# A change to a kernel

A Trainium2 kernel in raw Bass. Each change is traced through the code before it is run; then its result is given, and at the end why.

## The inputs

From the reference program:

~~~python
D_MODEL = 1024
BATCH = 1
SEQ = 1024
DEPTH = 2
DEC_BATCH = 8
DEC_SEQ = 4
PAST_LEN = 2048
PAGE_SIZE = 128
HEAD_DIM = 64
SSD_HEADS = 8
SSD_INNER = SSD_HEADS * HEAD_DIM
SSD_GROUPS = 2
SSD_STATE = 64
SSD_CONV_W = 4
SSD_CONV_DIM = SSD_INNER + 2 * SSD_GROUPS * SSD_STATE
SSD_CHUNK = 128
ATT_HEADS = 4
ATT_WIDTH = ATT_HEADS * HEAD_DIM
IDX_HEADS = 4
IDX_DIM = 64
TOPK_MAX = 256
Q_BLOCK = 128
ROPE_THETA = 10000.0
CC_GROUPS = 4
CC_WIDTH = CC_GROUPS * HEAD_DIM
CC_CONV_W = 31
MIX_WIDTH = SSD_INNER + ATT_WIDTH + CC_WIDTH
D_FF = 2816
FFN_CONV_W = 3
ALPHA = (2 * DEPTH) ** 0.25
BETA = (8 * DEPTH) ** -0.25
EPS = 1e-5
IN_SIZES = (SSD_INNER, SSD_CONV_DIM, SSD_HEADS,
            ATT_WIDTH, ATT_WIDTH, ATT_WIDTH,
            IDX_HEADS * IDX_DIM, IDX_DIM, IDX_HEADS,
            2 * CC_WIDTH)
D_IN = sum(IN_SIZES)
kernel_name = 'hybrid_ssd_dsa_conformer_decoder_step'
~~~

The reference program's inputs, by name, type and shape:

~~~text
x_prompt: float32 [1, 1024, 1024]
x_sample: float32 [8, 4, 1024]
cache_k: float32 [160, 2, 128, 4, 64]
cache_v: float32 [160, 2, 128, 4, 64]
cache_kidx: float32 [160, 2, 128, 64]
page_table: int32 [8, 16]
state_ssm: float32 [8, 2, 8, 64, 64]
state_ssd_conv: float32 [8, 2, 3, 768]
state_cc_conv: float32 [8, 2, 30, 256]
state_ffn_conv: float32 [8, 2, 2, 5632]
ln0_g: float32 [1024]
ln0_b: float32 [1024]
w_in: float32 [2, 1024, 2892]
ssd_conv_w: float32 [2, 4, 768]
ssd_conv_b: float32 [2, 768]
ssd_dt_bias: float32 [2, 8]
ssd_a_log: float32 [2, 8]
ssd_d: float32 [2, 8]
ssd_norm_g: float32 [2, 512]
cc_conv_w: float32 [2, 31, 256]
cc_conv_b: float32 [2, 256]
cc_ln_g: float32 [2, 256]
cc_ln_b: float32 [2, 256]
w_out: float32 [2, 1024, 1024]
ln1_g: float32 [2, 1024]
ln1_b: float32 [2, 1024]
ffn_w_up: float32 [2, 1024, 5632]
ffn_conv_w: float32 [2, 3, 5632]
ffn_conv_b: float32 [2, 5632]
ffn_w_down: float32 [2, 2816, 1024]
ln2_g: float32 [2, 1024]
ln2_b: float32 [2, 1024]
~~~

## The kernel

This version passes the check below. Parts that the changes do not touch are left out, as marked.

~~~python
from contextlib import ExitStack
import numpy as np
import concourse.bass as bass
from concourse import mybir
F32 = mybir.dt.float32
I32 = mybir.dt.int32
BF16 = mybir.dt.bfloat16
F16 = mybir.dt.float16
F32R = mybir.dt.float32r
ALU = mybir.AluOpType
ACT = mybir.ActivationFunctionType
AX = mybir.AxisListType
D_MODEL, SEQ, DEPTH, DEC_BATCH, DEC_SEQ, PAST_LEN, PAGE = 1024, 1024, 2, 8, 4, 2048, 128
HEAD, SSD_HEADS, SSD_STATE, SSD_W = 64, 8, 64, 4
SSD_INNER = SSD_HEADS * HEAD
SSD_CONV = SSD_INNER + 4 * SSD_STATE
ATT_HEADS, IDX_HEADS, TOPK = 4, 4, 256
CC_WIDTH, CC_W, D_FF, FFN_W = 256, 31, 2816, 3
ALPHA, EPS = (2 * DEPTH) ** 0.25, 1e-5
P = 128
NS = DEC_BATCH * DEC_SEQ
TOK = SEQ + NS
KT = D_MODEL // P
PAGES = PAST_LEN // PAGE
NCHUNK = SEQ // P
FF = D_FF // P
FG = 4
# ... lines 28 to 31 left out
QUARTERS = 4
QKEYS = PAST_LEN // QUARTERS
THIRD = TOK // 3
COLS = [(0, 512), (512, 512), (SEQ, NS)]
T_KI, T_QI, T_XBC, T_GATE, T_GLU, T_Z, T_K, T_Q, T_V = 0, 1, 3, 9, 11, 13, 17, 19, 21
N_IN = 23
DT_ROW, WI_ROW = 64, 96
# ... lines 39 to 45 left out
V_RMSG, V_D = _cols(4), _cols(4)
V_LN1G, V_LN1B, V_LN2G, V_LN2B = _cols(KT), _cols(KT), _cols(KT), _cols(KT)
V_FFW, V_FFB = _cols(2 * FF * FFN_W), _cols(2 * FF)
V_ALOG, V_DTB = _cols(SSD_HEADS), _cols(1)
NVEC = _at
# ... lines 51 to 57 left out
NCONST = _c
# ... lines 59 to 64 left out
SLOT = KT * P
NSLOT = 4
ROWS = DEC_BATCH * 16
JOBS = [("in", T_KI), ("in", T_QI), ("dup",), ("rotdup",), ("turn",), ("in", T_QI + 1), ("rot", T_QI), ("rot", T_QI + 1)]
N_IDX = len(JOBS)
for _j in range(T_XBC, N_IN):
    if _j == T_V:
        JOBS.append(("mean", "cc"))
    if _j == T_V + 1:
        JOBS.append(("var", "cc"))
    JOBS.append(("in", _j))
    if _j - 1 in (T_K, T_K + 1, T_Q, T_Q + 1):
# ... lines 77 to 92 stand in the diff
QUADS = DEC_BATCH // 4
LOADS += [(_k, _g) for _k in ("key", "value") for _g in range(STREAM)]
LOADS += [n for n in JOBS if n[0] in ("out", "up", "down")]
SLOTS, ARRIVED = {}, {}
_sum = [0] * NSLOT
for _n, _name in enumerate(LOADS):
    SLOTS[_name] = _n % NSLOT
# ... lines 100 to 112 stand in the diff
          ssm_in, ssd_in, cc_in, ffn_in, yT, kT_out, v_out, ki_out, ssm_p, ssm_s, ssd_out, cc_out, ffn_out):
    ctx = ExitStack()
    with ctx:
        def sb(name, shape, dt=F32):
            return ctx.enter_context(nc.sbuf_tensor(name, shape, dt))
        def sem(name):
            return ctx.enter_context(nc.semaphore(name))
# ... lines 120 to 123 left out
        X, X_PARTS = sb_twice("X", [P, KT, TOK])
        MIX, MIX_PARTS = sb_twice("MIX", [P, KT, TOK])
        VEC = sb("VEC", [P, NVEC])
        LN0 = sb("LN0", [P, 2 * KT])
        CONST = sb("CONST", [P, NCONST])
        PT = sb("PT", [1, DEC_BATCH * PAGES], I32)
        ONES = sb("ONES", [P, P])
        MEAN = {256: sb("MEAN256", [P, P]), 512: sb("MEAN512", [P, P]), 1024: sb("MEAN1024", [P, P])}
        EPSC = sb("EPSC", [P, 1])
        EXPA = sb("EXPA", [P, SSD_HEADS])
        RING, RING_PARTS = sb_twice("RING", [P, NSLOT, SLOT])
        WHIGH_PLAIN, WHIGH = sb_twice("WHIGH", [P, 2, SLOT])
        WORK, WORK_PARTS = sb_twice("WORK", [P, WORK_SIZE])
# ... lines 137 to 143 left out
        def view(*dims, parts=False):
            n = int(np.prod(dims))
            a = (WORK_PARTS if parts else WORK)[:, at[0]:at[0] + n]
            at[0] += n
            assert at[0] <= WORK_SIZE, at[0]
            if len(dims) == 2:
                return a.rearrange("p (a b) -> p a b", a=dims[0])
            if len(dims) == 3:
                return a.rearrange("p (a b c) -> p a b c", a=dims[0], b=dims[1])
            return a
        QT = view(2, TOK)
        KTL = view(2, TOK)
        VTOK = view(NCHUNK + 1, 256)
        DTT = view(NCHUNK + 1, SSD_HEADS)
        WIT = view(NCHUNK + 1, IDX_HEADS)
        qi_at = at[0]
        QI = view(2, TOK)
# ... lines 161 to 175 left out
        xbc_at = at[0]
# ... lines 177 to 198 left out
        QIS, WMAT = spare[:, 0:n_qis], spare[:, n_qis:n_qis + n_wmat].rearrange("p (q m) -> p q m", m=P)
# ... lines 200 to 203 left out
        DA, NCUM, WS = (view(NCHUNK + 1, SSD_HEADS) for _ in range(3))
        XDT, XW = view(SSD_HEADS, HEAD), view(SSD_HEADS, HEAD)
        YT = XDT.rearrange("p a b -> p (a b)").rearrange("p (t l) -> p t l", t=4)
        E2, CE = view(4, P), view(4, P)
        HP = view(4, HEAD)
        KQ = view(DEC_BATCH, 2, 32)
# ... lines 210 to 215 left out
        FRESH = view(QUADS, NS)
        IDENT16, CAUSAL16, CAUSAL16_S = (view(n // 2).bitcast(BF16) for n in (P, P, NS))
        HS = MIX[:, 4:6, :].rearrange("p a b -> p (a b)")[:, 0:DEC_BATCH * 256].rearrange(
# ... lines 219 to 223 left out
        REPQ = view(QUADS, P)
        SMAXES, SMAX = view(QUADS, QUARTERS + 1), view(QUADS)
        SSUMS, SSUM = view(QUADS, 2), view(QUADS)
        assert at[0] <= kept
        at[0] = qi_at
        PRT = view(PAGES + 1, P)
        OUTS = view(QUADS, 256)
        assert at[0] <= common
        at[0] = 0
        HIGH = view(KT, TOK, parts=True)
# ... lines 234 to 236 left out
        GATE = view(FFN_LEN)
        HIDH = view(NHID, TOK, parts=True)
        hid_at = at[0]
        HID = view(NHID, TOK)
# ... lines 241 to 256 stand in the diff
        vec_loaded, hist_loaded, stored = sem("vec_loaded"), sem("hist_loaded"), sem("stored")
        vector_step, scalar_step, pool_step = sem("vector_step"), sem("scalar_step"), sem("pool_step")
        hist_set, saved, conv_done, silu_done, cc_ready = (sem(n) for n in (
            "history_set", "states_saved", "conv_done", "silu_done", "cc_ready"))
# ... lines 261 to 266 stand in the diff
        ssm_loaded = sem("ssm_loaded")
        k_turned, k_copied, k_used, k_fresh, k_kept = (sem(n) for n in (
            "keys_turned", "keys_copied", "keys_used", "fresh_keys_scored", "key_scores_kept"))
        ssd = {n: sem("ssd_" + n) for n in ("da", "cum", "seg", "ws", "turned", "taken", "scores", "sums", "decay",
                                            "weighed", "y", "h", "state", "masked", "first_group")}
        att = {n: sem("att_" + n) for n in ("scores", "inverted", "masked", "exp", "normed", "turned", "copied", "out",
# ... lines 273 to 276 left out
        w_high, w_low, in_high, in_low, hid_high, hid_low = (sem(n) for n in (
# ... lines 278 to 300 left out
            def then_wait(self, ins):
                ins.then_inc(self.sem, 1)
                self.n += 1
                self.eng.wait_ge(self.sem, self.n)
# ... lines 305 to 315 left out
        def bank(b, n=512, rows=slice(0, P)):
            return PS[rows, 512 * b:512 * b + n]
        def job_psum(n, w=TOK, rows=slice(0, P), first=0):
            b = 3 * (n % 2) * 512 + first
            return PS[rows, b:b + w]
        def thirds(n):
            b = 3 * (n % 2) * 512
            return PS[:, b:b + 3 * 512].rearrange("p (a b) -> p a b", a=3)[:, :, 0:THIRD]
        def in_thirds(a):
            return a.rearrange("p (a b) -> p a b", a=3)
        def split_width(name):
            return min(FG, FF - name[1] * FG) if name[0] == "down" else KT
        def low_part(eng, m):
# ... lines 329 to 332 left out
            eng.tensor_tensor(low, raw, WHIGH[:, m % 2, 0:w].bitcast(F32), ALU.subtract).then_inc(w_low, 1)
        def await_full(eng, n):
            eng.wait_ge(full[n % 2], n // 2 + 1)
        def await_freed(eng, n):
            eng.wait_ge(free[n % 2], n // 2 + 1)
        def samples(a, seg_len, first, n):
# ... lines 339 to 364 stand in the diff
                sp.sem_clear(layer_sems)
                sp.sem_clear(engines_done)
                sp.drain().then_inc(cleared, 1)
                sp.wait_ge(acked, 4)
                sp.drain()
                sp.sem_clear(acked)
                sp.sem_clear(cleared)
                def store(dst, src):
                    sp.dma_start(dst, src).then_inc(stored, 16)
# ... lines 374 to 376 left out
                for n, name in enumerate(LOADS):
                    kind, slot = name[0], n % NSLOT
# ... lines 379 to 381 left out
                    elif name == ("key", NSLOT):
# ... lines 383 to 387 left out
                        for t in range(2):
                            store(kT_out[layer, t, :, :], KTL[:, t, :])
                        store(v_out[layer, 0:P, 0:NCHUNK, :], VTOK[:, 0:NCHUNK, :])
                        store(v_out[layer, 0:NS, NCHUNK, :], VTOK[0:NS, NCHUNK, :])
                    elif name == ("value", NSLOT):
                        sp.wait_ge(ssd["state"], NCHUNK)
# ... lines 394 to 400 stand in the diff
                        old = LOADS[n - NSLOT]
                        if old[0] in ("in", "out", "up", "down"):
                            await_full(sp, JOB[old])
                        elif old[0] == "value":
                            sp.wait_ge(v_used, old[1] + 1)
                        elif old[0] == "key":
                            sp.wait_ge(k_used, old[1] + 1)
                        else:
                            sp.wait_ge(tr_full, old[1] + 1)
                    if kind in ("kidx", "key", "value"):
                        load_pages(sp, layer, name, {"kidx": (0, 1), "key": (0, 1, 2, 3), "value": (0, 1, 2)}[kind])
# ... lines 412 to 418 stand in the diff
                        first, w = name[1] * FG * P, split_width(name) * P
                        sp.dma_start(RING[:, slot, 0:w], w_down[layer, name[2], :, first:first + w]
# ... lines 421 to 430 stand in the diff
            for n, t in MEAN.items():
# ... lines 432 to 438 stand in the diff
                stage.end()
                pool.memset(QIS_WMAT, 0.0).then_inc(pool_step, 1)
                pool.wait_ge(stored, 16 * 1)
# ... lines 442 to 469 left out
                for n, (i, h) in enumerate(BLOCKS):
                    pool.wait_ge(att["inverted"], n + 1)
                    s = SC[n % 4][:, 0:(i + 1) * P]
                    pool.tensor_scalar(s, s, RSUM[:, n:n + 1], 1.0, ALU.mult, ALU.mult).then_inc(att["normed"], 1)
# ... lines 474 to 480 stand in the diff
                    if i >= 2:
                        pool.wait_ge(u_conv, i - 1)
                        pool.wait_ge(ffn_saved, i - 1)
# ... lines 484 to 490 stand in the diff
                        if i + 1 < 2 * FF:
                            set_history(i + 1)
                        await_freed(pool, JOB[name])
# ... lines 494 to 506 left out
        def _(pe):
            def product(n, stationary, moving, k_tiles):
                if n >= 2:
                    await_freed(pe, n - 2)
                for first, w in COLS:
                    for k in range(k_tiles):
                        mm = pe.matmul(job_psum(n, w, first=first), stationary(k), moving(k)[:, first:first + w],
                                       start=k == 0, stop=k == k_tiles - 1)
                mm.then_inc(full[n % 2], 1)
            def split_product(m, moving, await_moving=None):
                name = SPLIT[m]
                n, tiles = JOB[name], split_width(name)
                await_freed(pe, n - 2)
                pe.wait_ge(w_low, m + 1)
                for k in range(tiles):
                    if await_moving is not None:
                        await_moving(k)
                    w = slice(k * P, (k + 1) * P)
                    wh, wl = WHIGH[:, m % 2, w], RING_PARTS[:, SLOTS[name], w]
                    xh, xl = moving(k)
                    for part, (a, x) in enumerate(((wh, xh), (wh, xl), (wl, xh))):
                        for third in range(3):
# ... lines 529 to 548 stand in the diff
                    await_freed(pe, n - 2)
                squares = norm_tmp(name)[0]
                for k in range(tiles):
                    pe.wait_ge(ln_sq, base + k + 1)
                    for first, w in COLS:
# ... lines 554 to 566 stand in the diff
                def project(n):
                    name = JOBS[n]
                    if name[0] == "in" and name[1] < T_V:
                        w = weights(name)
                        product(n, lambda k: w[:, k, :], lambda k: X[:, k, :], KT)
# ... lines 572 to 776 left out
                open_chunk(0)
                for ch in range(NCHUNK + 1):
                    key_ticks(ch)
# ... lines 780 to 786 stand in the diff
                    if p:
                        pe.wait_ge(att["masked"], 2 * p)
                    keys = (i + 1) * P
# ... lines 790 to 864 left out
                def sample_steps(p):
# ... lines 866 to 873 left out
                    if p >= 11:
                        for g in range(5 * (p - 11), min(5 * (p - 11) + 5, STREAM)):
                            yield lambda g=g: weigh_values(g)
# ... lines 877 to 889 left out
                for quad in range(QUADS):
                    for t in range(2):
                        mm = pe.transpose(bank(4)[:, (2 * quad + t) * P:(2 * quad + t + 1) * P],
# ... lines 893 to 910 stand in the diff
            def copy(dst, src):
                return act.activation(dst, src, ACT.Copy)
            def high_part(m):
                name = SPLIT[m]
                if m >= 2:
                    await_full(act, JOB[SPLIT[m - 2]])
                act.wait_ge(loaded[SLOTS[name]], ARRIVED[name])
                w = split_width(name) * P
                copy(WHIGH[:, m % 2, 0:w], ring(name)[:, 0:w]).then_inc(w_high, 1)
            def norm_squares(name):
                tiles, base = NORM_TILES[name], NORM_BASE[name]
                squares = norm_tmp(name)[0]
                mean = ("mean", name) in JOB
                for k in range(tiles):
                    if mean and k == tiles - 1:
                        await_freed(act, JOB[("mean", name)])
                    else:
                        act.wait_ge(ln_ready, base + k + 1)
# ... lines 929 to 935 stand in the diff
                rstd = norm_tmp(name)[1]
                await_full(act, n)
                if name == "cc":
                    act.wait_ge(saved, 8)
                act.activation(rstd, job_psum(n), ACT.Sqrt, bias=EPSC[:, :]).then_inc(free[n % 2], 1)
                for k in range(tiles):
# ... lines 942 to 954 stand in the diff
                step = Steps(act, scalar_step)
                act.wait_ge(vec_loaded, 16)
                act.activation(EXPA[:, :], VEC[:, V_ALOG:V_ALOG + SSD_HEADS], ACT.Exp)
# ... lines 958 to 1085 left out
                def copy_sample(m):
# ... lines 1087 to 1094 left out
                    else:
                        src = bank(7, 256, slice(0, NS)).rearrange("p (b x) -> p b x", x=32)[:, :, 0:16]
# ... lines 1097 to 1099 left out
                for p in range(len(BLOCKS) // 2 + 1):
# ... lines 1101 to 1108 left out
                    if p >= 11:
                        for g in range(5 * (p - 11), min(5 * (p - 11) + 5, STREAM - NSLOT)):
                            act.wait_ge(v_used, g + 1)
                            load_pages(act, layer, ("value", g + NSLOT), (3,))
                    if p >= 1:
                        copy_turned(2 * p - 2)
# ... lines 1115 to 1133 stand in the diff
                        await_full(act, n)
                        act.wait_ge(u_hist, i + 1)
                        u, ps = U[:, i % 2, :], thirds(n)
                        copy(u[:, FFN_H:FFN_H + 2 * THIRD].rearrange("p (a b) -> p a b", a=2), ps[:, 0:2, :])
# ... lines 1138 to 1142 left out
                    if m + 2 < len(SPLIT):
                        high_part(m + 2)
                    if name[0] == "up" and i % 2:
# ... lines 1146 to 1167 stand in the diff
                    dve.drain().then_inc(ln_ready, 1)
                dve.reciprocal(rstd, rstd).then_inc(ln_std, 1)
                dve.wait_ge(ln_std, NORM_ORDER[name])
# ... lines 1171 to 1191 stand in the diff
                step = Steps(dve, vector_step)
                dve.wait_ge(vec_loaded, 16)
                def convolve_by_taps(acc, src, taps, col, done):
                    w = acc.shape[-1]
                    step.then_wait(dve.tensor_scalar(acc, src[:, 0:w], v(col), None, ALU.mult))
                    for k in range(1, taps):
                        ins = dve.scalar_tensor_tensor(out=acc, in0=src[:, k:k + w], scalar=v(col + k), in1=acc,
# ... lines 1199 to 1575 left out
                for quad in range(QUADS):
                    ins = dve.tensor_scalar(OUTS[:, quad, :], bank(7)[:, quad * 256:(quad + 1) * 256], SSUM[:, quad:quad + 1],
# ... lines 1578 to 1580 left out
                for quad in range(QUADS):
                    for h in range(ATT_HEADS):
                        r, t = slice((h % 2) * HEAD, (h % 2) * HEAD + HEAD), h // 2
                        src = bank(4, 512, r)[:, (2 * quad + t) * P:(2 * quad + t + 1) * P].rearrange("p (b x) -> p b x", x=32)
# ... lines 1585 to 1612 stand in the diff
                        i, t = name[1], name[1] // 2
                        await_freed(dve, n)
                        if i % 2 == 0 and i:
# ... lines 1616 to 1630 left out
                    else:
# ... lines 1632 to 1634 left out
                        if g == 0:
                            step.then_wait(dve.tensor_tensor(MIX[:, j, :], HIGH[:, j, :].bitcast(F32), X_PARTS[:, j, :].bitcast(F32), ALU.add))
                            dve.scalar_tensor_tensor(out=y, in0=y, scalar=ALPHA, in1=thirds(n),
                                                     op0=ALU.mult, op1=ALU.add).then_inc(free[n % 2], 1)
                        else:
# ... lines 1640 to 1648 stand in the diff
    def put(name, x):
        at, w = CONSTS[name]
        assert x.shape[1] == w
# ... lines 1652 to 1673 left out
    part = t % QUARTERS
# ... lines 1675 to 1705 left out
    first = np.zeros((DEPTH, D_MODEL, P), np.float32)
# ... lines 1707 to 1782 left out
~~~

## The check

Each version is built for the chip and then run in the instruction-level simulator with its race detector on. The run must end, and the outputs must be finite and agree with the reference within bounds. A version can fail by a data race, a semaphore race, a deadlock, NaN or inf, wrong values, a read of memory that it has not written, or a refusal by the build. The simulator fills memory that was never written with NaN and refuses most reads of bytes that still belong to an earlier tile.

## Change 1, to the kernel above

~~~diff
--- before.py
+++ after.py
@@ -77,16 +77,14 @@
         JOBS.append(("rot", _j - 1))
 N_A = len(JOBS)
 JOBS.append(("var", "rms"))
-JOBS += [("out", _j) for _j in range(KT)]
-JOBS += [("mean", "ln1"), ("var", "ln1")]
+THIRDS = 3
+JOBS += [("out", _t, _j) for _t in range(THIRDS) for _j in range(KT)]
 _up = 0
 for _g in range(GROUPS):
     _end = min(2 * FG * (_g + 1) + 2, 2 * FF)
     JOBS += [("up", _i) for _i in range(_up, _end)] + [("down", _g, _j) for _j in range(KT)]
     _up = _end
-JOBS += [("mean", "ln2"), ("var", "ln2")]
 JOB = {name: n for n, name in enumerate(JOBS)}
-JOB[("mean", "ln0")], JOB[("var", "ln0")] = 0, 1
 STREAM = DEC_BATCH * PAGES // 4
 LOADS = [("in", _j) for _j in range(T_XBC)] + [("kidx", _g) for _g in range(STREAM)]
 LOADS += [("in", _j) for _j in range(T_XBC, N_IN)]
@@ -100,13 +98,15 @@
     _sum[_n % NSLOT] += 64 if _name[0] in ("kidx", "key", "value") else 16
     ARRIVED[_name] = _sum[_n % NSLOT]
 SPLIT = [n for n in JOBS if n[0] in ("out", "up", "down")]
-NORM_TILES = {"ln0": KT, "cc": 2, "rms": 4, "ln1": KT, "ln2": KT}
-NORM_BASE = {"ln0": 0, "cc": 0, "rms": 2, "ln1": 6, "ln2": 6 + KT}
+N_OUT = THIRDS * KT
+NORM_TILES = {"cc": 2, "rms": 4}
+NORM_BASE = {"cc": 0, "rms": 2}
 BLOCKS = [(i, h) for i in range(NCHUNK) for h in range(ATT_HEADS)]
 SCORED = [(i, h) for i in range(2, NCHUNK) for h in range(IDX_HEADS)]
 CHUNKS = [(c * P, P) for c in range(NCHUNK)] + [(SEQ, NS)]
-NORM_SKIP = {"ln0": 0, "cc": 0, "rms": 1, "ln1": 2, "ln2": 3}
-NORM_ORDER = {"ln0": 1, "cc": 1, "rms": 2, "ln1": 3, "ln2": 4}
+NORM_SKIP = {"cc": 0, "rms": 1}
+NORM_ORDER = {"cc": 1, "rms": 2}
+LN_FIRST = {"ln0": 0, "ln1": 0, "ln2": THIRDS}
 IDX_SCALE, ATT_SCALE = HEAD ** -0.5, HEAD ** -0.5
 WORK_SIZE = 25584
 def build(nc, xT, w_in, w_out, w_up, w_down, vec, ln0, const, pages, cache_k, cache_v, cache_kidx,
@@ -241,16 +241,15 @@
         at[0] = hid_at
         HIDL = view(NHID, TOK, parts=True)
         at[0] = WORK_SIZE - 3 * TOK
-        SQ_TOP, RSTD_TOP = view(2, TOK), view(TOK)
+        TOTAL, SQUARES, SUMSQ, RSTD = view(2, THIRD), view(2, THIRD), view(2, THIRD), view(THIRDS, THIRD)
         def ring(name):
             return RING[:, SLOTS[name], :]
         def cache_page(name):
             return ring(name)[:, 0:1024].rearrange("p (j n) -> p j n", j=4)
         const_loaded, set_up, cleared, engines_done, acked = (sem(n) for n in (
             "const_loaded", "set_up", "cleared", "engines_done", "acked"))
-        first_sum, vector_first_step = sem("first_sum"), sem("vector_first_step")
+        x_loaded, vector_first_step = [sem(f"x_loaded{t}") for t in range(THIRDS)], sem("vector_first_step")
         stage_done = sem("stage_done")
-        sum_ready = sem("sum_ready")
         full = [sem("bank_set_full0"), sem("bank_set_full1")]
         free = [sem("bank_set_free0"), sem("bank_set_free1")]
         loaded = [sem(f"slot_loaded{s}") for s in range(NSLOT)]
@@ -261,6 +260,8 @@
         soft_v, soft_a = sem("softplus_by_vector"), sem("softplus_by_scalar")
         ln_ready, ln_sq, ln_used, ln_std, ln_mul, ln_out = (sem(n) for n in (
             "norm_ready", "norm_squared", "norm_squares_used", "norm_rstd", "norm_scaled", "norm_out"))
+        tot = {n: sem("third_" + n) for n in ("sum", "mean", "centred", "squared", "taken", "var", "rstd", "inverse",
+                                              "scaled", "out")}
         idx_full, idx_relu, idx_added = sem("index_products"), sem("index_relu"), sem("index_added")
         tr_full, tr_copied, tr_used = sem("pages_turned"), sem("pages_copied"), sem("pages_used")
         v_used = sem("values_used")
@@ -339,26 +340,31 @@
             return a.rearrange("p (b s) -> p b s", s=seg_len)[:, :, first:first + n]
         def by_sample(a, n=DEC_SEQ):
             return a.rearrange("p (b t) -> p b t", t=n)
-        def norm_source(name):
-            return {"cc": (MIX, 6), "rms": (MIX, 0), "ln0": (X, 0), "ln1": (X, 0), "ln2": (MIX, 0)}[name]
         def norm_src(name, k):
-            t, first = norm_source(name)
-            return t[:, first + k, :]
+            return MIX[:, {"cc": 6, "rms": 0}[name] + k, :]
         def norm_tmp(name):
             if name == "cc":
                 return [MIX[:, 4, :], MIX[:, 5, :]], CC[:, 0, 0:TOK]
-            if name == "rms":
-                return [WORK[:, xbc_at:xbc_at + TOK], WORK[:, xbc_at + TOK:xbc_at + 2 * TOK]], WORK[:, qi_at:qi_at + TOK]
-            return [SQ_TOP[:, 0, :], SQ_TOP[:, 1, :]], RSTD_TOP
-        def norm_sum(name):
-            return GATE[:, 0:TOK] if name == "ln2" else RSTD_TOP
+            return [WORK[:, xbc_at:xbc_at + TOK], WORK[:, xbc_at + TOK:xbc_at + 2 * TOK]], WORK[:, qi_at:qi_at + TOK]
+        def third_of(a, t):
+            return a[..., t * THIRD:(t + 1) * THIRD]
+        def ln_src(name, k, t):
+            return third_of((MIX if name == "ln2" else X)[:, k, :], t)
+        def ln_total(name, t):
+            return {"ln0": third_of(WORK[:, 0:TOK], t), "ln1": TOTAL[:, t % 2, :], "ln2": third_of(GATE[:, 0:TOK], t)}[name]
+        def mean_bank(name, t):
+            return bank(6 if name == "ln1" else t, THIRD)
+        def var_bank(name, t):
+            return bank(7 if name == "ln1" else 3 + t, THIRD)
         def norm_width(name):
-            return MEAN[{"cc": CC_WIDTH, "rms": SSD_INNER}.get(name, D_MODEL)]
+            return MEAN[{"cc": CC_WIDTH, "rms": SSD_INNER}[name]]
         @block.sync
         def _(sp):
-            for dst, src in ((CONST[:, :], const), (X[:, :, :], xT), (LN0[:, :], ln0), (PT[:, :], pages)):
+            for t in range(THIRDS):
+                sp.dma_start(third_of(X[:, :, :], t), third_of(xT, t)).then_inc(x_loaded[t], 16)
+            for dst, src in ((LN0[:, :], ln0), (CONST[:, :], const), (PT[:, :], pages)):
                 sp.dma_start(dst, src).then_inc(const_loaded, 16)
-            sp.wait_ge(const_loaded, 64)
+            sp.wait_ge(const_loaded, 48)
             with sp.Fori(0, DEPTH) as layer:
                 sp.wait_ge(engines_done, 4)
                 sp.drain()
@@ -394,7 +400,7 @@
                         store(ssm_p[layer, :, :, :], HP[:, :, :])
                         sp.wait_ge(ssd["state"], NCHUNK + 1)
                         store(ssm_s[layer, :, :, :, :], HS[:, :, :, :])
-                    if name == ("out", NSLOT):
+                    if name == ("out", 0, NSLOT):
                         sp.wait_ge(stage_done, 4 * 5)
                         sp.dma_start(FFO[:, :, FFN_H:], ffn_in[layer, :, :, :]).then_inc(hist_loaded, 16)
                     if n >= NSLOT:
@@ -412,7 +418,7 @@
                     elif kind == "in":
                         sp.dma_start(RING[:, slot, 0:KT * P], w_in[layer, name[1], :, :]).then_inc(loaded[slot], 16)
                     elif kind == "out":
-                        sp.dma_start(RING[:, slot, 0:KT * P], w_out[layer, name[1], :, :]).then_inc(loaded[slot], 16)
+                        sp.dma_start(RING[:, slot, 0:KT * P], w_out[layer, name[2], :, :]).then_inc(loaded[slot], 16)
                     elif kind == "up":
                         sp.dma_start(RING[:, slot, 0:KT * P], w_up[layer, name[1], :, :]).then_inc(loaded[slot], 16)
                     else:
@@ -421,10 +427,13 @@
                                      ).then_inc(loaded[slot], 16)
                 sp.wait_ge(ffn_saved, 2 * FF)
                 store(ffn_out[layer, :, :, :], FFO[:, :, :])
-                sp.wait_ge(stored, 16 * 10)
+                for t in range(THIRDS - 1):
+                    sp.wait_ge(tot["out"], KT * (LN_FIRST["ln2"] + t + 1))
+                    store(third_of(yT, t), third_of(X[:, :, :], t))
+                sp.wait_ge(stored, 16 * 12)
                 sp.wait_ge(stage_done, 4 * 6)
-            store(yT, X[:, :, :])
-            sp.wait_ge(stored, 16 * 11)
+            store(third_of(yT, THIRDS - 1), third_of(X[:, :, :], THIRDS - 1))
+            sp.wait_ge(stored, 16 * 13)
         @block.gpsimd
         def _(pool):
             pool.memset(ONES[:, :], 1.0)
@@ -432,7 +441,7 @@
                 pool.memset(t[:, :], 1.0 / n)
             pool.memset(EPSC[:, :], EPS)
             pool.drain().then_inc(set_up, 1)
-            pool.wait_ge(const_loaded, 64)
+            pool.wait_ge(const_loaded, 48)
             with pool.Fori(0, DEPTH) as layer:
                 between_layers(pool)
                 stage = Stages(pool)
@@ -474,7 +483,7 @@
                 stage.end()
                 for b in range(2):
                     pool.memset(U[:, b, 0:FFN_H], 0.0)
-                for m in range(KT + 2):
+                for m in range(N_OUT + 2):
                     low_part(pool, m)
                 pool.wait_ge(hist_loaded, 48)
                 def set_history(i):
@@ -484,7 +493,7 @@
                     pool.tensor_copy(samples(U[:, i % 2, FFN_S0:], FFN_SEG, 0, FFN_H),
                                      by_sample(FFO[:, i, FFN_H:], FFN_H)).then_inc(u_hist, 1)
                 set_history(0)
-                for m in range(KT, len(SPLIT)):
+                for m in range(N_OUT, len(SPLIT)):
                     name = SPLIT[m]
                     if name[0] == "up":
                         i = name[1]
@@ -529,20 +538,47 @@
                             mm = pe.matmul(thirds(n)[:, third, :], a, x[:, third * THIRD:(third + 1) * THIRD],
                                            start=k == 0 and part == 0, stop=k == tiles - 1 and part == 2)
                 mm.then_inc(full[n % 2], 1)
+            def split_third(m, t, moving, await_moving, last):
+                name = SPLIT[m]
+                n, tiles = JOB[name], split_width(name)
+                await_freed(pe, n - 2)
+                pe.wait_ge(w_low, m + 1)
+                for k in range(tiles):
+                    await_moving(k)
+                    w = slice(k * P, (k + 1) * P)
+                    wh, wl = WHIGH[:, m % 2, w], RING_PARTS[:, SLOTS[name], w]
+                    xh, xl = moving(k)
+                    for part, (a, x) in enumerate(((wh, xh), (wh, xl), (wl, xh))):
+                        mm = pe.matmul(thirds(n)[:, 0 if name[0] == "out" else t, :], a, third_of(x, t),
+                                       start=k == 0 and part == 0, stop=k == tiles - 1 and part == 2)
+                if last:
+                    mm.then_inc(full[n % 2], 1)
+            def ln_mean(name, t):
+                q = LN_FIRST[name] + t
+                pe.wait_ge(tot["sum"], q + 1)
+                if name == "ln1" and t:
+                    pe.wait_ge(tot["centred"], KT * q)
+                pe.matmul(mean_bank(name, t), MEAN[D_MODEL][:, :], ln_total(name, t), start=True, stop=True
+                          ).then_inc(tot["mean"], 1)
+            def ln_var_of_sum(t):
+                pe.wait_ge(tot["taken"], 7 * t + 7)
+                if t:
+                    pe.wait_ge(tot["rstd"], t)
+                pe.matmul(var_bank("ln1", t), MEAN[D_MODEL][:, :], SUMSQ[:, t % 2, :], start=True, stop=True
+                          ).then_inc(tot["var"], 1)
+            def ln_var(name, t):
+                q = LN_FIRST[name] + t
+                for k in range(KT):
+                    pe.wait_ge(tot["squared"], KT * q + k + 1)
+                    pe.matmul(var_bank(name, t), MEAN[D_MODEL][:, :], SQUARES[:, k % 2, :], start=k == 0, stop=k == KT - 1
+                              ).then_inc(tot["taken"] if k < KT - 1 else tot["var"], 1)
             def weights(name):
                 pe.wait_ge(loaded[SLOTS[name]], ARRIVED[name])
                 return ring(name).rearrange("p (k m) -> p k m", m=P)
             def norm_mean(name):
-                if ("mean", name) in JOB:
-                    tiles, n = NORM_TILES[name], JOB[("mean", name)]
-                    if name == "cc":
-                        pe.wait_ge(cc_ready, 2)
-                    if name == "cc":
-                        product(n, lambda k: norm_width(name)[:, :], lambda k: norm_src(name, k), tiles)
-                    else:
-                        if name != "ln0":
-                            pe.wait_ge(sum_ready, 1 if name == "ln1" else 2)
-                        product(n, lambda k: norm_width(name)[:, :], lambda k: norm_sum(name), 1)
+                tiles, n = NORM_TILES[name], JOB[("mean", name)]
+                pe.wait_ge(cc_ready, 2)
+                product(n, lambda k: norm_width(name)[:, :], lambda k: norm_src(name, k), tiles)
             def norm_var(name):
                 tiles, base, n = NORM_TILES[name], NORM_BASE[name], JOB[("var", name)]
                 if n >= 2:
@@ -554,13 +590,12 @@
                         mm = pe.matmul(job_psum(n, w, first=first), norm_width(name)[:, :],
                                        squares[k % 2][:, first:first + w], start=k == 0, stop=k == tiles - 1)
                     mm.then_inc(full[n % 2] if k == tiles - 1 else ln_used, 1)
-            def norm(name):
-                norm_mean(name)
-                norm_var(name)
-            pe.wait_ge(const_loaded, 64)
             pe.wait_ge(set_up, 1)
-            pe.wait_ge(first_sum, 1)
-            norm("ln0")
+            for t in range(THIRDS):
+                ln_mean("ln0", t)
+            for t in range(THIRDS):
+                ln_var("ln0", t)
+            pe.wait_ge(const_loaded, 48)
             with pe.Fori(0, DEPTH) as layer:
                 between_layers(pe)
                 stage = Stages(pe)
@@ -780,7 +815,7 @@
                     close_chunk(ch)
                     if ch < NCHUNK:
                         open_chunk(ch + 1)
-                norm("rms")
+                norm_var("rms")
                 stage.end()
                 def scores(p):
                     i, t = divmod(p, 2)
@@ -893,18 +928,39 @@
                                           OUTS[:, quad, t * P:(t + 1) * P], c("ident"))
                 mm.then_inc(smp["out"], 1)
                 stage.end()
-                for m in range(KT):
-                    split_product(m, lambda k: (HIGH[:, k, :], MIX_PARTS[:, k, :]), lambda k: pe.wait_ge(in_low, k + 1))
-                norm("ln1")
-                for m in range(KT, len(SPLIT)):
+                def mixed(k):
+                    return HIGH[:, k, :], MIX_PARTS[:, k, :]
+                def normed(k):
+                    return HIGH[:, k, :], X_PARTS[:, k, :]
+                for m in range(N_OUT):
+                    t, j = SPLIT[m][1:]
+                    split_third(m, t, mixed, lambda k: pe.wait_ge(in_low, k + 1 if t == 0 else KT + 2 * k + t), True)
+                    if t and j == 1:
+                        ln_mean("ln1", t - 1)
+                    if t and j == 4:
+                        ln_var_of_sum(t - 1)
+                def up_third(u, t):
+                    split_third(N_OUT + u, t, normed, lambda k: pe.wait_ge(in_low, N_OUT + KT * t + k + 1), t == THIRDS - 1)
+                up_third(0, 0)
+                ln_mean("ln1", 2)
+                up_third(0, 1)
+                up_third(1, 0)
+                ln_var_of_sum(2)
+                up_third(1, 1)
+                up_third(0, 2)
+                up_third(1, 2)
+                for m in range(N_OUT + 2, len(SPLIT)):
                     name = SPLIT[m]
                     if name[0] == "up":
-                        split_product(m, lambda k: (HIGH[:, k, :], X_PARTS[:, k, :]), lambda k: pe.wait_ge(in_low, KT + k + 1))
+                        split_product(m, normed)
                     else:
                         first = name[1] * FG
                         split_product(m, lambda k: (HIDH[:, (first + k) % NHID, :], HIDL[:, (first + k) % NHID, :]),
                                       lambda k: pe.wait_ge(hid_low, first + k + 1))
-                norm("ln2")
+                for t in range(THIRDS):
+                    ln_mean("ln2", t)
+                for t in range(THIRDS):
+                    ln_var("ln2", t)
                 stage.end()
         @block.scalar
         def _(act):
@@ -929,7 +985,42 @@
                     if k >= 2:
                         act.wait_ge(ln_used, base - NORM_SKIP[name] + k - 1)
                     act.activation(squares[k % 2], norm_src(name, k), ACT.Square).then_inc(ln_sq, 1)
-            def norm(name, func, gcol, bcol, dst, params=VEC, high=None):
+            def ln_squares(name, t, ks):
+                q = LN_FIRST[name] + t
+                for k in ks:
+                    act.wait_ge(tot["centred"], KT * q + k + 1)
+                    if name == "ln1":
+                        used = {0: 7 * q - 1, 1: 7 * q, 2: 7 * q + 1}.get(k, 7 * q + max(k - 2, 1))
+                    else:
+                        used = 7 * q + max(k - 1, 0)
+                        if k == 1 and t:
+                            act.wait_ge(tot["var"], q)
+                    if used > 0:
+                        act.wait_ge(tot["taken"], used)
+                    act.activation(SQUARES[:, k % 2, :], ln_src(name, k, t), ACT.Square).then_inc(tot["squared"], 1)
+            def ln_rstd(name, t):
+                q = LN_FIRST[name] + t
+                act.wait_ge(tot["var"], q + 1)
+                act.activation(RSTD[:, t, :], var_bank(name, t), ACT.Sqrt, bias=EPSC[:, :]).then_inc(tot["rstd"], 1)
+            def ln_out_parts(name, t, ks, gcol, bcol, params, high=None):
+                q = LN_FIRST[name] + t
+                for k in ks:
+                    act.wait_ge(tot["scaled"], KT * q + k + 1)
+                    src, bias, scale = ln_src(name, k, t), params[:, bcol + k:bcol + k + 1], params[:, gcol + k:gcol + k + 1]
+                    if high is not None:
+                        act.activation(third_of(high[:, k, :], t), src, ACT.Identity, bias=bias, scale=scale
+                                       ).then_inc(in_high, 1)
+                    act.activation(third_of(X[:, k, :], t), src, ACT.Identity, bias=bias, scale=scale
+                                   ).then_inc(tot["out"], 1)
+            def ln_all(name, gcol, bcol, params):
+                for t in range(THIRDS):
+                    ln_squares(name, t, range(KT))
+                    if t:
+                        ln_rstd(name, t - 1)
+                        ln_out_parts(name, t - 1, range(KT), gcol, bcol, params)
+                ln_rstd(name, THIRDS - 1)
+                ln_out_parts(name, THIRDS - 1, range(KT), gcol, bcol, params)
+            def norm(name, func, gcol, bcol, dst, params=VEC):
                 if name != "cc":
                     norm_squares(name)
                 tiles, base, n = NORM_TILES[name], NORM_BASE[name], JOB[("var", name)]
@@ -942,13 +1033,10 @@
                     act.wait_ge(ln_mul, base + k + 1)
                     bias = 0.0 if bcol is None else params[:, bcol + k:bcol + k + 1]
                     scale = params[:, gcol + k:gcol + k + 1]
-                    if high is not None:
-                        act.activation(high[:, k, :], norm_src(name, k), func, bias=bias, scale=scale
-                                       ).then_inc(in_high, 1)
                     act.activation(dst[:, k, :], norm_src(name, k), func, bias=bias, scale=scale).then_inc(ln_out, 1)
-            act.wait_ge(const_loaded, 64)
+            act.wait_ge(const_loaded, 48)
             act.wait_ge(set_up, 1)
-            norm("ln0", ACT.Identity, 0, KT, X, LN0)
+            ln_all("ln0", 0, KT, LN0)
             with act.Fori(0, DEPTH) as layer:
                 between_layers(act)
                 stage = Stages(act)
@@ -1115,19 +1203,38 @@
                         copy_turned(2 * p - 1)
                 stage.end()
                 high_part(0)
+                for k in range(KT):
+                    copy(third_of(HIGH[:, k, :], 0), third_of(MIX[:, k, :], 0)).then_inc(in_high, 1)
                 high_part(1)
-                for k in range(KT):
-                    copy(HIGH[:, k, :], MIX[:, k, :]).then_inc(in_high, 1)
-                for m in range(2, KT + 2):
-                    high_part(m)
-                norm("ln1", ACT.Identity, V_LN1G, V_LN1B, X, high=HIGH)
+                def ln1_outs(t, ks):
+                    ln_out_parts("ln1", t, ks, V_LN1G, V_LN1B, VEC, HIGH)
+                def high_input(t, k):
+                    copy(third_of(HIGH[:, k, :], t), third_of(MIX[:, k, :], t)).then_inc(in_high, 1)
+                for m in range(N_OUT):
+                    t, j = SPLIT[m][1:]
+                    if t == 0:
+                        high_input(1, j)
+                        high_input(2, j)
+                    high_part(m + 2)
+                    if t >= 1 and j in (2, 3, 4):
+                        ln_squares("ln1", t - 1, {2: range(0, 4), 3: range(4, 6), 4: range(6, 8)}[j])
+                    if t >= 1 and j == 5:
+                        ln_rstd("ln1", t - 1)
+                    if t >= 1 and j in (6, 7):
+                        ln1_outs(t - 1, range(0, 3) if j == 6 else range(3, 6))
+                    if t == 2 and j == 0:
+                        ln1_outs(0, range(6, 8))
+                ln1_outs(1, range(6, 8))
+                ln_squares("ln1", 2, range(KT))
+                ln_rstd("ln1", 2)
+                ln1_outs(2, range(KT))
                 def silu_gate(j):
                     act.wait_ge(u_conv, 2 * j + 1)
                     if j >= 1:
                         act.wait_ge(hid_done, j)
                     act.activation(GATE[:, 0:FFN_LEN - FFN_H], FACC[:, 0, 0:FFN_LEN - FFN_H], ACT.Silu,
                                    bias=v(V_FFB + 2 * j)).then_inc(gate_done, 1)
-                for m in range(KT, len(SPLIT)):
+                for m in range(N_OUT, len(SPLIT)):
                     name = SPLIT[m]
                     n, i = JOB[name], name[1]
                     if name[0] == "up":
@@ -1146,22 +1253,18 @@
                         t = i // 2
                         act.wait_ge(hid_done, t + 1)
                         copy(HIDH[:, t % NHID, :], HID[:, t % NHID, :]).then_inc(hid_high, 1)
-                norm("ln2", ACT.Identity, V_LN2G, V_LN2B, X)
+                ln_all("ln2", V_LN2G, V_LN2B, VEC)
                 stage.end()
         @block.vector
         def _(dve):
             def norm_centre(name):
-                tiles = NORM_TILES[name]
-                if ("mean", name) in JOB:
-                    n = JOB[("mean", name)]
-                    await_full(dve, n)
-                    for k in range(tiles):
-                        s = norm_src(name, k)
-                        dve.tensor_tensor(s, s, job_psum(n), ALU.subtract).then_inc(
-                            free[n % 2] if k == tiles - 1 else ln_ready, 1)
-            def norm(name, then=None):
-                if name != "cc":
-                    norm_centre(name)
+                n, tiles = JOB[("mean", name)], NORM_TILES[name]
+                await_full(dve, n)
+                for k in range(tiles):
+                    s = norm_src(name, k)
+                    dve.tensor_tensor(s, s, job_psum(n), ALU.subtract).then_inc(
+                        free[n % 2] if k == tiles - 1 else ln_ready, 1)
+            def norm(name):
                 tiles, rstd = NORM_TILES[name], norm_tmp(name)[1]
                 await_freed(dve, JOB[("var", name)])
                 if ("mean", name) in JOB:
@@ -1171,21 +1274,44 @@
                 for k in range(tiles):
                     s = norm_src(name, k)
                     dve.tensor_tensor(s, s, rstd, ALU.mult).then_inc(ln_mul, 1)
-                    if then is not None and k >= 2:
-                        then(k - 2)
-                if then is not None:
-                    then(tiles - 2)
-                    then(tiles - 1)
-            def add_up(name, k, own):
-                total = norm_sum(name)
-                if k:
-                    own.then_wait(dve.tensor_tensor(total, norm_src(name, 0) if k == 1 else total, norm_src(name, k), ALU.add))
-            dve.wait_ge(const_loaded, 64)
+            def add_up(total, first, own, k, following):
+                ins = dve.tensor_tensor(total, first if k == 1 else total, following, ALU.add)
+                if k == KT - 1:
+                    ins.then_inc(tot["sum"], 1)
+                else:
+                    own.then_wait(ins)
+            def ln_centre(name, t, k):
+                q = LN_FIRST[name] + t
+                if k == 0:
+                    dve.wait_ge(tot["mean"], q + 1)
+                s = ln_src(name, k, t)
+                dve.tensor_tensor(s, s, mean_bank(name, t), ALU.subtract).then_inc(tot["centred"], 1)
+            def ln_inverse(name, t):
+                q = LN_FIRST[name] + t
+                dve.wait_ge(tot["rstd"], q + 1)
+                dve.reciprocal(RSTD[:, t, :], RSTD[:, t, :]).then_inc(tot["inverse"], 1)
+                dve.wait_ge(tot["inverse"], q + 1)
+            def ln_scale(name, t, k):
+                s = ln_src(name, k, t)
+                dve.tensor_tensor(s, s, RSTD[:, t, :], ALU.mult).then_inc(tot["scaled"], 1)
+            def ln_all(name):
+                for t in range(THIRDS):
+                    for k in range(KT):
+                        ln_centre(name, t, k)
+                    if t:
+                        ln_inverse(name, t - 1)
+                        for k in range(KT):
+                            ln_scale(name, t - 1, k)
+                ln_inverse(name, THIRDS - 1)
+                for k in range(KT):
+                    ln_scale(name, THIRDS - 1, k)
             first_steps = Steps(dve, vector_first_step)
-            for k in range(KT):
-                add_up("ln0", k, first_steps)
-            dve.drain().then_inc(first_sum, 1)
-            norm("ln0")
+            for t in range(THIRDS):
+                dve.wait_ge(x_loaded[t], 16)
+                for k in range(1, KT):
+                    add_up(ln_total("ln0", t), ln_src("ln0", 0, t), first_steps, k, ln_src("ln0", k, t))
+            dve.wait_ge(const_loaded, 48)
+            ln_all("ln0")
             with dve.Fori(0, DEPTH) as layer:
                 between_layers(dve)
                 stage = Stages(dve)
@@ -1585,28 +1711,64 @@
                         dve.tensor_copy(by_sample(MIX[r, 4 + t, SEQ + 16 * quad:SEQ + 16 * quad + 16]),
                                         src[:, :, h * DEC_SEQ:(h + 1) * DEC_SEQ])
                 stage.end()
-                def low_input(stream, parts, k):
-                    dve.tensor_tensor(parts[:, k, :], stream[:, k, :], HIGH[:, k, :].bitcast(F32), ALU.subtract
-                                      ).then_inc(in_low, 1)
-                def low_x(k):
-                    dve.wait_ge(in_high, KT + k + 1)
-                    dve.wait_ge(ln_out, NORM_BASE["ln1"] + k + 1)
-                    low_input(X, X_PARTS, k)
+                def low_input(t, k):
+                    dve.wait_ge(in_high, KT * t + k + 1 if t == 0 else KT + 2 * k + t)
+                    dve.tensor_tensor(third_of(MIX_PARTS[:, k, :], t), third_of(MIX[:, k, :], t),
+                                      third_of(HIGH[:, k, :], t).bitcast(F32), ALU.subtract).then_inc(in_low, 1)
+                def low_x(t, k):
+                    dve.wait_ge(in_high, N_OUT + KT * t + k + 1)
+                    dve.wait_ge(tot["out"], KT * t + k + 1)
+                    x = third_of(X[:, k, :], t)
+                    dve.tensor_tensor(third_of(X_PARTS[:, k, :], t), x, third_of(HIGH[:, k, :], t).bitcast(F32),
+                                      ALU.subtract).then_inc(in_low, 1)
                 for k in range(KT):
-                    dve.wait_ge(in_high, k + 1)
-                    low_input(MIX, MIX_PARTS, k)
-                for j in range(KT):
-                    n = JOB[("out", j)]
-                    await_full(dve, n)
-                    x = in_thirds(X[:, j, :])
-                    dve.scalar_tensor_tensor(out=x, in0=x, scalar=ALPHA, in1=thirds(n),
-                                             op0=ALU.mult, op1=ALU.add).then_inc(free[n % 2], 1)
-                    await_freed(dve, n)
-                    add_up("ln1", j, step)
-                dve.drain().then_inc(sum_ready, 1)
-                norm("ln1", low_x)
+                    low_input(0, k)
+                def add_square(t, k):
+                    dve.wait_ge(tot["squared"], KT * t + k + 1)
+                    if k > 1:
+                        dve.wait_ge(tot["taken"], 7 * t + k - 1)
+                    dve.tensor_tensor(SUMSQ[:, t % 2, :], SQUARES[:, 0, :] if k == 1 else SUMSQ[:, t % 2, :],
+                                      SQUARES[:, k % 2, :], ALU.add).then_inc(tot["taken"], 1)
+                def ln1_third(t):
+                    for k in range(KT):
+                        ln_centre("ln1", t, k)
+                        yield
+                        if k >= 2:
+                            add_square(t, k - 1)
+                            yield
+                    add_square(t, KT - 1)
+                    yield
+                    ln_inverse("ln1", t)
+                    yield
+                    for k in range(KT + 2):
+                        if k < KT:
+                            ln_scale("ln1", t, k)
+                            yield
+                        if k >= 2:
+                            low_x(t, k - 2)
+                            yield
+                for t in range(THIRDS):
+                    normed = ln1_third(t - 1) if t else iter(())
+                    for j in range(KT):
+                        n = JOB[("out", t, j)]
+                        await_full(dve, n)
+                        x = third_of(X[:, j, :], t)
+                        dve.scalar_tensor_tensor(out=x, in0=x, scalar=ALPHA, in1=thirds(n)[:, 0, :],
+                                                 op0=ALU.mult, op1=ALU.add).then_inc(free[n % 2], 1)
+                        await_freed(dve, n)
+                        if j:
+                            add_up(ln_total("ln1", t), third_of(X[:, 0, :], t), step, j, x)
+                        if t == 0:
+                            low_input(1, j)
+                            low_input(2, j)
+                        for _ in range({1: 5, 2: 5, 3: 5, 5: 3, 6: 6, 7: 8}.get(j, 0)):
+                            next(normed, None)
+                    for _ in normed:
+                        pass
+                for _ in ln1_third(THIRDS - 1):
+                    pass
                 wide = FFN_LEN - FFN_H
-                for m in range(KT, len(SPLIT)):
+                for m in range(N_OUT, len(SPLIT)):
                     name = SPLIT[m]
                     n = JOB[name]
                     if name[0] == "up":
@@ -1640,9 +1802,14 @@
                             dve.tensor_tensor(y, y, thirds(n), ALU.add).then_inc(free[n % 2], 1)
                         if g == GROUPS - 1:
                             await_freed(dve, n)
-                            add_up("ln2", j, step)
-                dve.drain().then_inc(sum_ready, 1)
-                norm("ln2")
+                            if 0 < j < KT - 1:
+                                step.then_wait(dve.tensor_tensor(GATE[:, 0:TOK], MIX[:, 0, :] if j == 1 else GATE[:, 0:TOK],
+                                                                 MIX[:, j, :], ALU.add))
+                            elif j:
+                                for t in range(THIRDS):
+                                    total = ln_total("ln2", t)
+                                    dve.tensor_tensor(total, total, ln_src("ln2", j, t), ALU.add).then_inc(tot["sum"], 1)
+                ln_all("ln2")
                 stage.end()
 def _constants():
     a = np.zeros((P, NCONST), np.float32)
~~~

### Trace

1. Hunks in order.
 - JOBS: `out` becomes 24 jobs (third, j); the mean/var jobs of ln0, ln1, ln2 go.
 - Tables: `NORM_*` keep cc and rms; `N_OUT`=24, `LN_FIRST`.
 - WORK top: `TOTAL, SQUARES, SUMSQ, RSTD` replace `SQ_TOP, RSTD_TOP`.
 - Semaphores: `x_loaded[3]` and ten `tot[...]`; `first_sum`, `sum_ready` go.
 - Helpers: `third_of`, `ln_src`, `ln_total`; mean banks t or 6, var banks 3+t or 7.
 - SP: X loaded in three DMAs, yT stored by thirds, `stored` 12 and 13.
 - Pool: loops use `N_OUT`.
 - PE: `split_third`, `ln_mean`, `ln_var_of_sum`, `ln_var`, interleaved `up_third`.
 - ACT: `ln_squares`, `ln_rstd`, `ln_out_parts`, `ln_all`, new out loop.
 - DVE: `add_up`, `ln_centre`, `ln_scale`, generator `ln1_third`, new ln2 sum.

2. Space. THIRD = 1056/3 = 352. The new views take 3·(2·352) + 3·352 = 3168 words, exactly the `3 * TOK` reserved. The hidden-layer buffers may overlap this top. HID is produced only after `up` jobs fill, and an `up` job fills only after third 2 of `in_low`, which follows every ln1 use of the top. In ln2 the running total stays in GATE until j=7, so SQUARES is first written after all downs are freed.

3. X load. Each third has its own semaphore, and DVE waits `x_loaded[t], 16` before reading it. The Trainium skill's DMA page says only the full 16 means all data landed, and warns about DMAs sharing a semaphore. The three constant DMAs share `const_loaded`, but every wait is for 48, the full total. LN0 is first read by ACT after that wait; MEAN by PE after `set_up`.

4. ln0 counts. DVE raises `sum` once per third and PE waits q+1. Squares: k=2 waits `taken` 7q+1, k=3 7q+2, while PE raises `taken` for k=0..6. For the next third, k=0 reuses the buffer of k=6, needing 7q; k=1 reuses that of k=7, covered by `act.wait_ge(tot["var"], q)`. Banks 0-2 hold means and 3-5 variances, so no bank is rewritten within a norm.

5. Does `tot` restart at zero for ln1, whose `LN_FIRST` is also 0? `sp.sem_clear(layer_sems)` is printed, but the definition of `layer_sems` is left out. The removed ln0 and the cc norm also both began at base 0, so a clear lies between. Whether it covers the new names rests on unseen lines.

6. Out stage inputs. ACT makes `in_high` 1..8 for third 0, then per j thirds 1 and 2: third t, k arrives at 8+2k+t. DVE waits `KT + 2 * k + t` and raises `in_low` in the same order; PE waits the same value. In trip m=0, ACT copies before `high_part(2)` blocks on out 0, and out 0 needs only the eight third-0 lows. No cycle there.

7. Generator budget. Centre and squares yield 1+1+6·2+1 = 15, inverse 1, scale/low 16: 32. DVE grants 5+5+5+3+6+8 = 32.

8. Deadlock test, t=1. PE issues out(1,0), out(1,1), then the mean after `sum` ≥ 1. DVE at j=1 runs c0,c1,c2,sq1,c3; sq1 needs `squared` 2. ACT gives it at j=2 after full out(1,2), which needs out(1,0) freed: already done. ACT k=2 needs centred 3 and taken 1, both reached. At j=2, sq4 needs squared 5, from ACT at j=3; out(1,3) needs (1,1) freed, done. At j=3, sq6 and sq7 need ACT at j=4, and out(1,4) needs (1,2) freed, done. PE then reaches `ln_var_of_sum(0)` with taken 7. ACT takes the root at j=5, and DVE's inverse at j=5 waits for that.

9. Last steps of that third: DVE at j=7 waits for outs 6 and 7, which ACT makes at t=2, j=0 after full out(2,0). That job needs out(1,6) freed, already done. For t=2 they come directly after ACT's loop. This closes without help from DVE.

10. Squares buffers in ln1: `taken` is raised by DVE for k=1..7. ACT k=0 waits 7q-1 (the add of old k=6), k=1 waits 7q, k=2 and k=3 wait 7q+1, k=4 waits 7q+2. Each matches the last reader. SUMSQ reads its predecessor after `taken` 7t+k-1. Bank 6 is rewritten only after centred 8q; bank 7 only after `rstd` ≥ t.

11. Can ACT overwrite HIGH third t with ln1 output while PE still reads it for out? Third 0 is rewritten at t=1, j=6, after `high_part` awaited out(1,6). Third 2 is rewritten after `high_part(25)` awaited out(2,7). PE matmuls finish in order, as the tensor engine page states, so the reads are over. `in_high` then continues as 24+8t+k+1, which `low_x` awaits along with `tot["out"]`.

12. Interleaved ups. up 0 and up 1 use different bank sets, and each third starts its own bank, so `start` clears no sibling's bits. Their `full` rises only on the final third; until then both WHIGH halves and ring slots stay held, since `high_part(26)` and the ring reload wait on it. `ln_mean("ln1", 2)` precedes the wait for third 1. `ln_var_of_sum(2)` needs only ACT and DVE. Afterwards `up_third(1, 1)` and third 2 follow `in_low` 48.

13. Removed waits. `await_moving=None` for later ups is covered by the third-2 waits. PE `norm("rms")` formerly skipped the mean, so `norm_var` is the same work. Job numbers shrink for everyone through JOB.

14. ln2. Counters after ln1 are sum 3, mean 3, centred 24, squared 24, taken 21, var 3, fitting q=3. For j=1..6 GATE accumulates with `then_wait`; j=7 adds per third and raises `sum`. All banks are freed then. Both DVE and PE raise `taken` in one layer, but PE's come only after squares that waited for 21.

15. Stores. SP waits `tot["out"]` 32 and 40, then stores thirds 0 and 1; `stored` is 10+2 = 12, final 13. Layer 0's yT stores land before layer 1 starts. `third_of` uses an Ellipsis on access patterns; nothing printed shows a refusal.

16. The riskiest new access is ACT rewriting HIGH and X by thirds while PE still multiplies other thirds; `high_part`'s await and the `in_low` thresholds close it. No fault follows from the printed lines, so a pass is expected, with the unseen clear list as remaining doubt.

Verdict before the run: it passes the check (chance of passing: 82 in 100).

### Result

The version passed the check. It also gave the right result on a Trainium2 chip.

## Why change 1 passed

A near version failed with a semaphore race:

~~~text
SemaphoreRace: DVE (I-18746) waits for semaphore $105 x_loaded >= 16, which can be met by SP (I-52) (incremented it to 16) and also by SP (I-54) (incremented it to 48): on hardware the wait may pass after either.
~~~

From that version to this one:

~~~diff
--- before.py
+++ after.py
@@ -249,5 +249,5 @@
         const_loaded, set_up, cleared, engines_done, acked = (sem(n) for n in (
             "const_loaded", "set_up", "cleared", "engines_done", "acked"))
-        x_loaded, vector_first_step = sem("x_loaded"), sem("vector_first_step")
+        x_loaded, vector_first_step = [sem(f"x_loaded{t}") for t in range(THIRDS)], sem("vector_first_step")
         stage_done = sem("stage_done")
         full = [sem("bank_set_full0"), sem("bank_set_full1")]
@@ -362,5 +362,5 @@
         def _(sp):
             for t in range(THIRDS):
-                sp.dma_start(third_of(X[:, :, :], t), third_of(xT, t)).then_inc(x_loaded, 16)
+                sp.dma_start(third_of(X[:, :, :], t), third_of(xT, t)).then_inc(x_loaded[t], 16)
             for dst, src in ((LN0[:, :], ln0), (CONST[:, :], const), (PT[:, :], pages)):
                 sp.dma_start(dst, src).then_inc(const_loaded, 16)
@@ -1308,5 +1308,5 @@
             first_steps = Steps(dve, vector_first_step)
             for t in range(THIRDS):
-                dve.wait_ge(x_loaded, 16 * (t + 1))
+                dve.wait_ge(x_loaded[t], 16)
                 for k in range(1, KT):
                     add_up(ln_total("ln0", t), ln_src("ln0", 0, t), first_steps, k, ln_src("ln0", k, t))
~~~

The place most easily broken is the first load. X now arrives in three DMAs, and DVE starts summing a third as soon as that third is said to be loaded. What keeps this right is `x_loaded` being a list, `[sem(f"x_loaded{t}") for t in range(THIRDS)]`. Each DMA increments `x_loaded[t]`, and DVE waits `dve.wait_ge(x_loaded[t], 16)`, so only one DMA can bring each semaphore to 16.

The near version put all three DMAs on one `x_loaded` and waited `16 * (t + 1)`. Its message says that the wait for 16 can be met by I-52 and also by I-54, which brought the count to 48. These are likely the first and third X loads.

The deciding rule behind the message: a DMA's increment that a wait did not count must be ordered after that wait or after the increments that it counted, and the later X loads' increments are ordered after neither. The Trainium skill's DMA page gives the physical reason. A DMA's 16 increments come from engines that finish independently, so two DMAs in flight on one semaphore can fill a count before the first has landed. DVE could then sum parts of X that have not arrived. That effect on a chip was not run for the near version.

The three constant loads still share `const_loaded`, safely: every printed wait asks for 48, the full total.

The trace in hindsight. The forecast was right. Step 3 decided it: one semaphore per third, each waited at its full 16, with `const_loaded` waited at 48.

Two steps are false in part. Step 12 says "`up_third(1, 1)` and third 2 follow `in_low` 48". The wait is `N_OUT + KT * t + k + 1`, so `up_third(1, 1)` needs at most 24 + 8 + 8 = 40; only third 2 needs 48. The conclusion stands. Step 13 says "Job numbers shrink for everyone through JOB": the `out` jobs go from 8 to 24 while only the two `ln1` jobs between them and the `up` jobs go, so every `up` and `down` number grows by 14 and the earlier jobs keep theirs. Nothing breaks, since the numbers are looked up in `JOB` and 14 is even, so each job keeps its bank set.

These counts hold on recount: 32 generator yields against 32 granted, and `taken` 21 before ln2.

Step 5 rested on the left-out definition of `layer_sems`, and step 15 on unprinted support for the Ellipsis slice. The pass settles both for this build.

To carry over. When one load is split into several DMAs so that a consumer can start on the first part, check that each part awaited separately has its own semaphore, unless the later parts' increments are ordered after the wait or after the increments that it counts. A shared one is safe where every wait asks for the total of all its DMAs.
